# A change to a kernel

A Trainium2 kernel in Tile. Each change is traced through the code before it is run; then its result is given, and at the end why.

## The inputs

From the reference program:

~~~python
D_MODEL = 1024
BATCH = 1
SEQ = 256
DEPTH = 2
D_MIX = D_MODEL
SB_WIDTH = D_MIX // 2
CONV_WIDTH = D_MIX - SB_WIDTH
SB_HEAD_DIM = 64
SB_HEADS = SB_WIDTH // SB_HEAD_DIM
CONV_K = 3
Q_BLOCK = 128
D_FF = 7 * D_MODEL // 2
N_EXPERTS = 8
TOP_K = 2
D_PLE = 256
N_DENSE = (DEPTH + 1) // 2
N_MOE = DEPTH // 2
D_IN_PROJ = 3 * SB_WIDTH + 3 * CONV_WIDTH
EPS = 1e-6
kernel_name = "hybrid_stickbreak_shortconv_moe_ple"
_drawn_inputs = setup_inputs
def setup_inputs(seed: int = 0) -> dict:
    key = jax.random.key(seed)
    ks = jax.random.split(key, 24)
    def nrm(k, shape, scale):
        return jax.random.normal(k, shape, jnp.float32) * scale
    def gain(k, shape):
        return 1.0 + 0.02 * jax.random.normal(k, shape, jnp.float32)
    return {
        "x": nrm(ks[0], (BATCH, SEQ, D_MODEL), 1.0),
        "p": nrm(ks[1], (DEPTH, BATCH, SEQ, D_PLE), 1.0),
        "mix_norm_g": gain(ks[2], (DEPTH, D_MODEL)),
        "w_in": nrm(ks[3], (DEPTH, D_MODEL, D_IN_PROJ), D_MODEL ** -0.5),
        "q_norm_g": gain(ks[4], (DEPTH, SB_HEAD_DIM)),
        "k_norm_g": gain(ks[5], (DEPTH, SB_HEAD_DIM)),
        "conv_w": nrm(ks[6], (DEPTH, CONV_K, CONV_WIDTH), CONV_K ** -0.5),
        "conv_b": nrm(ks[7], (DEPTH, CONV_WIDTH), 0.02),
        "attn_out_g": gain(ks[8], (DEPTH, SB_WIDTH)),
        "conv_out_g": gain(ks[9], (DEPTH, CONV_WIDTH)),
        "w_o": nrm(ks[10], (DEPTH, D_MIX, D_MODEL), D_MIX ** -0.5),
        "ffn_norm_g": gain(ks[11], (DEPTH, D_MODEL)),
        "dense_w1": nrm(ks[12], (N_DENSE, D_MODEL, D_FF), D_MODEL ** -0.5),
        "dense_w3": nrm(ks[13], (N_DENSE, D_MODEL, D_FF), D_MODEL ** -0.5),
        "dense_w2": nrm(ks[14], (N_DENSE, D_FF, D_MODEL), D_FF ** -0.5),
        "router_w": nrm(ks[15], (N_MOE, D_MODEL, N_EXPERTS), D_MODEL ** -0.5),
        "moe_w1": nrm(ks[16], (N_MOE, N_EXPERTS, D_MODEL, D_FF), D_MODEL ** -0.5),
        "moe_w3": nrm(ks[17], (N_MOE, N_EXPERTS, D_MODEL, D_FF), D_MODEL ** -0.5),
        "moe_w2": nrm(ks[18], (N_MOE, N_EXPERTS, D_FF, D_MODEL), D_FF ** -0.5),
        "ple_norm_g": gain(ks[19], (DEPTH, D_MODEL)),
        "ple_gate_w": nrm(ks[20], (DEPTH, D_MODEL, D_MODEL), D_MODEL ** -0.5),
        "ple_proj_w": nrm(ks[21], (DEPTH, D_PLE, D_MODEL), D_PLE ** -0.5),
    }
def setup_inputs(seed=0):
    import zlib
    import numpy as np
    out = dict(_drawn_inputs(seed))
    spreads = {}
    factors = {'q_norm_g': 3.925,
     'k_norm_g': 7.594,
     'attn_out_g': 2.98,
     'conv_out_g': 2.71,
     'ple_norm_g': 29.512,
     'ffn_norm_g': 3.111}
    for name, (base, spread) in spreads.items():
        noise = np.random.default_rng([zlib.crc32(name.encode()), seed]).standard_normal(out[name].shape)
        drawn = base * np.exp(spread * noise) if base else spread * noise
        out[name] = __import__('jax').numpy.asarray(drawn.astype(out[name].dtype))
    for name, factor in factors.items():
        out[name] = (out[name] * factor).astype(out[name].dtype)
    return out
~~~

## The kernel

This version passes the check below. Parts that the changes do not touch are left out, as marked.

~~~python
from contextlib import ExitStack
import concourse.bass as bass
import concourse.tile as tile
from concourse import mybir
from concourse._compat import with_exitstack
F32 = mybir.dt.float32
BF16 = mybir.dt.bfloat16
F32R = mybir.dt.float32r
I32 = mybir.dt.int32
AF = mybir.ActivationFunctionType
ALU = mybir.AluOpType
AX = mybir.AxisListType
PSUM = bass.MemoryType.PSUM
P = 128
D = 1024
S = 256
NT = S // P
KD = D // P
NE = 8
NH = 8
DH = 64
NB = 7
PART = 1024
NPART = 5
LOADS = (9, 14)
EMB = 2
EPS = 1e-6
G_MIX, G_FFN, G_PLE = 0, 16, 32
G_ATT, G_CONV = 48, 56
C_W, C_B = 64, 88
G_Q, G_K = 96, 98
ROUTER = 100
NPAR = 164
C_ID, C_LT, C_IOTA, C_E = 0, 128, 256, 384
NCONST = 448
@with_exitstack
def trunk(ctx: ExitStack, tc: tile.TileContext, a, out):
    nc = tc.nc
    pool = lambda name, bufs=1, **k: ctx.enter_context(tc.tile_pool(name=name, bufs=bufs, **k))
    const = pool("const")
    state = pool("state")
    rawp = pool("rawp", 14)
    wp = pool("wp", NPART)
    xp = pool("xp", 1)
    small = pool("small", 2)
    junkp = pool("junkp", 1)
    acc = pool("acc", 4, space=PSUM)
    mm = pool("mm", 2, space=PSUM)
    tp = pool("tp", 2, space=PSUM)
    tc.keep_in_program_order(nc.scalar.preload_act_table_set("natural_log_exp_and_others"))
    par = const.tile([P, NPAR], F32, name="par")
    nc.sync.dma_start(par, a["par"])
    cst = const.tile([P, NCONST], F32, name="cst")
    ident = cst[:, C_ID:C_ID + P]
    lt = cst[:, C_LT:C_LT + P]
    iota = cst[:, C_IOTA:C_IOTA + P]
    elow = cst[:, C_E:C_E + 64].rearrange("p (e f) -> p e f", f=NE)
    mhalf = const.tile([P, 8], F32, name="mhalf")
    nc.vector.memset(mhalf, -0.5)
    gtr = const.tile([P, P], F32R, name="gtr")
    onesr = const.tile([P, P], F32R, name="onesr")
    one1 = const.tile([P, 1], F32, name="one1")
    nc.vector.memset(one1, 1.0)
    gqk = const.tile([P, 2], F32, name="gqk")
    nc.vector.scalar_tensor_tensor(gqk, par[:, G_Q:G_Q + 2], 0.125, par[:, G_K:G_K + 2],
                                   op0=ALU.mult, op1=ALU.mult)
    h = [state.tile([P, D], F32, name=f"h{t}") for t in range(NT)]
    def load(src, w=2048, n=1):
        raw = rawp.tile([P, w], F32, tag="raw", name="raw")
        for i in range(n):
            cs = slice(i * w // n, (i + 1) * w // n)
            nc.sync.dma_start(raw[:, cs], src[:, cs])
        return raw
    def split(raw, w=PART, pieces=1, eng=nc.vector):
        wh = wp.tile([P, w], F32R, tag="wh", name="wh")
        wl = wp.tile([P, w], F32R, tag="wl", name="wl")
        n = w // pieces
        for i in range(pieces):
            cs = slice(i * n, (i + 1) * n)
            nc.scalar.copy(wh[:, cs], raw[:, cs])
            eng.tensor_sub(wl[:, cs], raw[:, cs], wh[:, cs].bitcast(F32))
        return wh, wl
    def emb(l):
        return [(a["pT"][l].rearrange("p k s -> p (k s)"), S), (a["w_p"][l], D)]
    plan = []
    for l in range(2):
        plan += [(a["w_in"][l, j, hf], 512 if j < 3 else S) for j in range(6) for hf in range(2)]
        plan += [(a["w_o"][l, n, i], 512) for i in range(2) for n in range(2)]
        for e in range(1 if l == 0 else NE):
            up = [a[n] if l == 0 else a[n][e] for n in (("d_w1", "d_w3") if l == 0 else ("m_w1", "m_w3"))]
            dn = a["d_w2"] if l == 0 else a["m_w2"][e]
            plan += [[(w[b, hf], 512) for w in up for hf in range(2)] + [(dn[b, hf], D) for hf in range(2)]
                     + (emb(l) if (l, e, b) in ((0, 0, NB - 2), (1, NE - 1, EMB - 1)) else [])
                     for b in range(NB)]
        plan += [(a["w_g"][l, n, hf], 512) for n in range(2) for hf in range(2)]
    flat = []
    late = []
    for i, x in enumerate(plan):
        if isinstance(x, list):
            flat += x[:4] + late
            late = x[4:]
            if i + 1 == len(plan) or not isinstance(plan[i + 1], list):
                flat += late
                late = []
        else:
            flat.append(x)
    plan = flat
    parts = [(x, c) for x in plan for c in range(-(-x[0].shape[-1] // PART))]
    ready = []
    raws = {}
    used = [0]
    pieces = [2]
    ahead = [NPART]
    def loads(upto):
        for i in range(len(ready), min(upto, len(parts))):
            (src, n), c = parts[i]
            if i not in raws:
                w = src.shape[-1]
                raw = load(src, w, 2 if i < 4 else 1)
                for j in range(-(-w // PART)):
                    raws[i + j] = raw[:, j * PART:min(w, (j + 1) * PART)]
    def prepare(upto, eng=nc.vector):
        loads(upto)
        while len(ready) < min(upto, len(parts)):
            i = len(ready)
            n = parts[i][0][1]
            raw = raws.pop(i)
            ready.append([x.rearrange("p (k n) -> p k n", n=n) for x in split(raw, raw.shape[-1], pieces[0], eng)])
    def weights(src=None, n=None, once=False, keep=0):
        if src is not None:
            width = src.shape[-1]
            raw = load(src, width)
            pw = min(width, PART)
            p = [[x.rearrange("p (k n) -> p k n", n=n) for x in split(raw[:, c:c + pw], pw)]
                 for c in range(0, width, pw)]
        else:
            (src, n), _ = parts[used[0]]
            i0, m = used[0], -(-src.shape[-1] // PART)
            used[0] += m
            prepare(max(i0 + m, i0 + ahead[0] - keep))
            p = ready[i0:i0 + m]
            ready[i0:i0 + m] = [None] * m
        kp = p[0][0].shape[1]
        seen = set()
        def at(k):
            c = k // kp
            if once and c not in seen:
                seen.add(c)
                if c:
                    prepare(i0 + c + ahead[0])
            return [x[:, k % kp, :] for x in p[c]]
        return at
    def mm3(ps, lh, ll, rh, rl, start, stop):
        nc.tensor.matmul(ps, ll, rh, start=start, stop=False)
        nc.tensor.matmul(ps, lh, rl, start=False, stop=False)
        nc.tensor.matmul(ps, lh, rh, start=False, stop=stop)
    def rstd(dst, ss, n):
        ms = small.tile(list(ss.shape), F32, tag="ms", name="ms")
        nc.vector.tensor_scalar(ms, ss, 1.0 / n, EPS, op0=ALU.mult, op1=ALU.add)
        nc.gpsimd.tensor_tensor(dst, ms, mhalf[:, 0:ss.shape[-1]], op=ALU.pow)
    class TokenRstd:
        def __init__(self, src=None):
            self.src = src or h
            self.ss = small.tile([P, 2, NT], F32, tag="ss", name="ss")
            self.r = None
        def part(self, n):
            for t in range(NT):
                junk = junkp.tile([P, 512], BF16, tag="junk", name="junk")
                nc.scalar.activation(junk, self.src[t][:, n * 512:(n + 1) * 512], AF.Square,
                                     accum_out=self.ss[:, n, t:t + 1])
        def done(self):
            nc.vector.tensor_add(self.ss[:, 0, :], self.ss[:, 0, :], self.ss[:, 1, :])
            self.r = small.tile([P, NT], F32, tag="r", name="r")
            rstd(self.r, self.ss[:, 0, :], D)
    def scaled_split(dh, dl, src, g):
        nc.scalar.activation(dh, src, AF.Identity, scale=g)
        nc.vector.scalar_tensor_tensor(dl, src, g, dh.bitcast(F32), op0=ALU.mult, op1=ALU.subtract)
    def x_tiles(raw=False):
        return [rawp.tile([P, KD, S], F32R, tag="raw", name=n) if raw else xp.tile([P, KD, S], F32R, tag=n, name=n)
                for n in ("xh", "xl")]
    class Transposed:
        def __init__(self, g0, other=(mm, "mm"), raw=False, src=None):
            self.g0, self.other, self.src = g0, other, src or h
            self.h, self.l = x_tiles(raw)
            self.rs = TokenRstd(self.src)
        def step(self, k):
            pts = []
            for kk, (pl, tag) in enumerate(((tp, "t"), self.other)):
                pts.append(pl.tile([P, 512], F32, tag=tag, name="pt"))
                for t in range(NT):
                    nc.tensor.transpose(pts[kk][:, t * P:(t + 1) * P],
                                        self.src[t][:, (k + kk) * P:(k + kk + 1) * P], ident)
            for kk in range(2):
                scaled_split(self.h[:, k + kk, :], self.l[:, k + kk, :], pts[kk][:, 0:S],
                             par[:, self.g0 + k + kk:self.g0 + k + kk + 1])
        def rest(self):
            self.step(4)
            self.step(6)
            if ahead[0] < NPART:
                ahead[0] = NPART
                prepare(used[0] - 2 + NPART)
            self.rs.part(0)
            self.rs.part(1)
            self.rs.done()
    def run(chunks, between=()):
        between = dict(between)
        for i, c in enumerate(chunks):
            c()
            for f in between.get(i, ()):
                f()
    def gemm_tokens(xh, xl, k0s, pss, done, srcs=None, first=False, final=False):
        chunks = []
        held = {}
        def chunk(i, t, ks=range(4)):
            if t == 0 and 0 in ks:
                held[i] = weights(*((srcs[i], 512) if srcs is not None else ()))
            if i == 0 and t == 0 and 0 in ks:
                held["ps"] = pss()
            ts = slice(t * P, (t + 1) * P)
            for k in ks:
                kk = k0s[i] + k
                mm3(held["ps"][t], xh[:, kk, ts], xl[:, kk, ts], *held[i](k),
                    start=(i == 0 and k == 0), stop=(i == len(k0s) - 1 and k == 3))
            if i == len(k0s) - 1 and 3 in ks:
                done(t, held["ps"][t])
        def halves(i, t):
            if i == 0:
                held["c"] = [held["ps"][t], *pss(1)]
            for c in range(2):
                cs = slice(c * S, (c + 1) * S)
                ps = held["c"][c][:, 0:S]
                for k in range(4):
                    kk = k0s[i] + k
                    mm3(ps, xh[:, kk, t * P:(t + 1) * P], xl[:, kk, t * P:(t + 1) * P], *[x[:, cs] for x in held[i](k)],
                        start=(i == 0 and k == 0), stop=(i == len(k0s) - 1 and k == 3))
                if i == len(k0s) - 1:
                    done(t, [ps, ps], (c,))
        def both(i):
            for k in range(4):
                for t in range(NT):
                    chunk(i, t, (k,))
        for i in range(len(k0s)):
            if i == 0 and first:
                chunks += [lambda: both(0), lambda: None]
                continue
# ... lines 246 to 249 left out
    def banks(name, pl=acc, tag="acc"):
        return lambda n=NT: [pl.tile([P, 512], F32, tag=tag, name=name) for _ in range(n)]
    def mixer(l, xt, after):
        with tc.tile_pool(name="att", bufs=2) as ap, tc.tile_pool(name="att1", bufs=1) as a1:
            if l == 0:
                xh, xl = x_tiles()
                rs = TokenRstd()
                xsq = rawp.tile([P, KD, S], F32, tag="raw", name="xsq")
                raw = rawp.tile([P, 4, 512], F32, tag="raw", name="raw")
                xr = rawp.tile([P, KD, S], F32, tag="raw", name="xr")
                ready.extend([wp.tile([P, 2, 512], F32R, tag=n, name=n) for n in ("wh", "wl")] for _ in range(2))
                src = plan[0][0].rearrange("p (k n) -> p k n", n=512)
                for k in range(4):
                    nc.sync.dma_start(xr[:, k, :], a["xT"][:, k, :])
# ... lines 264 to 277 left out
            qk = rawp.tile([P, 2, 4, S], F32, tag="raw", name="qk")
            qT, kT = qk[:, 0], qk[:, 1]
            vg = {}
            def v_g():
                if not vg:
                    t = rawp.tile([P, 2, 1024], F32, tag="raw", name="vg")
                    vg["v"] = t[:, 0].rearrange("p (t d) -> p t d", t=NT)
                    vg["g"] = t[:, 1].rearrange("p (c s) -> p c s", c=4)
                return vg["v"], vg["g"]
            qn = rawp.tile([P, 2 * NT, 512], F32, tag="raw", name="qn")
            def tokens_in():
                pq = tp.tile([P, 512], F32, tag="t", name="pq")
                for t in range(NT):
                    nc.tensor.matmul(pq[:, t:t + 1], xsq[:, 0, t * P:(t + 1) * P], one1, start=True, stop=True)
                rs.r = small.tile([P, NT], F32, tag="r", name="r")
                rstd(rs.r, pq[:, 0:NT], D)
                nc.sync.dma_start(cst, a["cst"])
            def consts():
                gt = rawp.tile([P, P], F32, tag="raw", name="gt")
                nc.sync.dma_start(gt, a["gt"])
                nc.gpsimd.tensor_copy(gtr, gt)
                nc.gpsimd.tensor_copy(onesr, one1.broadcast_to([P, P]))
            def load_h():
                for t in range(NT):
                    nc.sync.dma_start(h[t], a["x"][t])
            def qkv_done(j):
                def done(t, ps):
# ... lines 305 to 310 left out
                    s8 = small.tile([P, NH], F32, tag="s8", name="s8")
                    nc.vector.reduce_sum(s8, n.rearrange("p (a d) -> p a d", d=DH), axis=AX.X)
                    r8 = small.tile([P, NH], F32, tag="r8", name="r8")
# ... lines 314 to 319 left out
            def head_T(j, t):
                def go():
                    pt = tp.tile([P, 512], F32, tag="t", name="pt")
                    n = qn[:, j * NT + t, :]
                    for c in range(4):
                        nc.tensor.transpose(pt[:, c * P:(c + 1) * P], n[:, c * P:(c + 1) * P], ident)
                    pv = pt.rearrange("p (c q) -> p c q", q=P)
                    if j == 0:
                        nc.vector.tensor_copy(qT[:, :, t * P:(t + 1) * P], pv)
                    else:
                        nc.scalar.activation(kT[:, :, t * P:(t + 1) * P], pv, AF.Identity, scale=gqk[:, l:l + 1])
                return go
            rbc = a1.tile([P, S], F32, tag="rbc", name="rbc")
            r2bc = a1.tile([P, S], F32, tag="r2bc", name="r2bc")
            def spread():
                rb = a1.tile([P, NT, P], F32, tag="bs", name="rb")
                prb = tp.tile([P, 512], F32, tag="t", name="prb")
                for t in range(NT):
                    nc.vector.tensor_scalar(rb[:, t, :], onesr.bitcast(F32), rs.r[:, t:t + 1], None, op0=ALU.mult)
                    nc.tensor.matmul(prb[:, t * P:(t + 1) * P], rb[:, t, :], ident, start=True, stop=True)
                nc.scalar.copy(rbc, prb[:, 0:S])
                nc.scalar.activation(r2bc, prb[:, 0:S], AF.Square)
            mh, ml = x_tiles(True)
            sqs = [a1.tile([P, S], F32, tag=f"sqs{i}", name="sqs") for i in range(2)]
            def mixed(i, k, src):
                gcol = (G_ATT, G_CONV)[i] + l * 4 + k
                scaled_split(mh[:, i * 4 + k, :], ml[:, i * 4 + k, :], src, par[:, gcol:gcol + 1])
                if k == 0:
                    nc.scalar.activation(sqs[i], src, AF.Square)
                else:
                    sq = ap.tile([P, S], F32, tag="sqk", name="sqk", bufs=1)
                    nc.scalar.activation(sq, src, AF.Square)
                    nc.gpsimd.tensor_add(sqs[i], sqs[i], sq)
            mask = lt.rearrange("p (o q) -> p o q", o=1).broadcast_to([P, 2, P])
            hd = {}
            def two(i):
                return [(i + j, slice(j * DH, (j + 1) * DH)) for j in range(2)]
            def scores(i):
                zs = [acc.tile([P, 512], F32, tag="acc", name="z") for _ in range(2)]
# ... lines 359 to 363 left out
                tt = [ap.tile([P, 384], F32, tag="tt", name="tt", bufs=6) for _ in range(2)]
                for j in range(2):
# ... lines 366 to 368 left out
                    sp = ap.tile([P, 3, P], F32, tag="sp", name="sp", bufs=2)
# ... lines 370 to 372 left out
                    sph = ap.tile([P, 3, P], F32R, tag="sph", name="sph")
                    nc.scalar.copy(sph, sp)
                    spl = ap.tile([P, 3, P], F32R, tag="spl", name="spl")
# ... lines 376 to 378 left out
            def weigh(i):
                sph, spl, lb = hd[i]
                later = acc.tile([P, 512], F32, tag="acc", name="later")
# ... lines 382 to 391 left out
            def values(i):
                v = vg["v"]
                po = tp.tile([P, 512], F32, tag="t", name="po")
                w = [hd.pop(j) for j, _ in two(i)]
                for j, hs in two(i):
                    nc.tensor.matmul(po[hs, 0:S], v[:, 0, j * DH:(j + 1) * DH],
                                     w[j - i].rearrange("p c q -> p (c q)")[:, 0:S], start=True, stop=False)
                for j, hs in two(i):
                    nc.tensor.matmul(po[hs, P:S], v[:, 1, j * DH:(j + 1) * DH], w[j - i][:, 2, :],
                                     start=False, stop=True)
                mixed(0, i // 2, po[:, 0:S])
            held = {}
            def conv_chunk(j, c):
                if c % 2 == 0:
                    held["w"] = weights()
                ps = mm.tile([P, 512], F32, tag="mm", name="pu")
# ... lines 408 to 417 left out
                else:
                    bs = a1.tile([P, S], F32, tag="bs", name="bs")
                    nc.vector.tensor_mul(bs, ps[:, 0:S], rbc)
                    cv = ap.tile([P, S], F32, tag="cv", name="cv")
# ... lines 422 to 433 left out
            for j in range(3):
                cs = gemm_tokens(xh, xl, (0, 4), banks("pj"), qkv_done(j), first=(l == 0 and j == 0))
                chunks += cs
            for j in range(3):
# ... lines 438 to 455 left out
            if l:
                put(8, lambda: tc.keep_in_program_order(
                    nc.scalar.preload_act_table_set("natural_log_exp_and_others")))
            run(chunks, between)
            rm = [None, None]
            wait = []
            def part_rstd(i):
                pss_ = tp.tile([P, 512], F32, tag="t", name="pss")
                for t in range(NT):
                    nc.tensor.matmul(pss_[:, t:t + 1], sqs[i][:, t * P:(t + 1) * P], one1,
                                     start=True, stop=True)
                rm[i] = small.tile([P, NT], F32, tag=f"rm{i}", name="rm")
                rstd(rm[i], pss_[:, 0:NT], 512)
                while wait:
                    wait.pop(0)()
            def out_done(i, n):
                def done(t, ps):
                    def add():
                        hn = h[t][:, n * 512:(n + 1) * 512]
                        nc.vector.scalar_tensor_tensor(hn, ps, rm[i][:, t:t + 1], hn, op0=ALU.mult, op1=ALU.add)
                    if rm[i] is None:
                        wait.append(add)
                    else:
                        add()
                return done
# ... lines 481 to 493 left out
    def hidden_T(m, fp):
        pt = tp.tile([P, 512], F32, tag="t", name="pt")
        for c in range(4):
            nc.tensor.transpose(pt[:, c * P:(c + 1) * P], m[:, c * P:(c + 1) * P], ident)
        th = fp.tile([P, 4, P], F32R, tag="th", name="th")
        tl = fp.tile([P, 4, P], F32R, tag="tl", name="tl")
        pv = pt.rearrange("p (c q) -> p c q", q=P)
        nc.scalar.copy(th, pv)
        nc.vector.tensor_sub(tl, pv, th.bitcast(F32))
        return th, tl
    def dense(l, xt, fill, nxt):
        with tc.tile_pool(name="ffn", bufs=4) as fp:
            xh, xl = xt.h, xt.l
            accs = [[None] * 2 for _ in range(NT)]
            def down_part(b, hf, hts, w, n, t):
                if accs[t][n] is None:
                    accs[t][n] = acc.tile([P, 512], F32, tag="acc", name="y")
                th, tl = hts[t]
                for c in range(2):
                    mm3(accs[t][n], th[:, hf * 2 + c, :], tl[:, hf * 2 + c, :],
                        *[x[:, n * 512:(n + 1) * 512] for x in w(c)],
                        start=(b == 0 and hf == 0 and c == 0),
                        stop=(b == NB - 1 and hf == 1 and c == 1))
            def down(b, hf, hts):
                w = weights()
                for n in range(2):
                    for t in range(NT):
                        down_part(b, hf, hts, w, n, t)
            prev = None
            for b in range(NB):
                ss = {}
                ms = {}
                def gate_done(t, ps):
                    ss[t] = fp.tile([P, 512], F32, tag="s", name="s", bufs=2)
                    nc.scalar.activation(ss[t], ps, AF.Silu, scale=xt.rs.r[:, t:t + 1])
                def up_done(t, ps):
                    ms[t] = fp.tile([P, 512], F32, tag="m", name="m", bufs=2)
                    nc.vector.scalar_tensor_tensor(ms[t], ps, xt.rs.r[:, t:t + 1], ss[t],
                                                   op0=ALU.mult, op1=ALU.mult)
                c1 = gemm_tokens(xh, xl, (0, 4), banks("p1", mm, "mm"), gate_done)
                c3 = gemm_tokens(xh, xl, (0, 4), banks("p3", mm, "mm"), up_done)
                between = {}
                if b == 0:
                    between[0] = [xt.rest]
                elif b == 1:
                    between[0] = [lambda ms=first: prev.extend(hidden_T(ms[t], fp) for t in range(NT))]
                run(c1 + c3, between)
                if b == 0:
                    first, prev = ms, []
                    continue
                down(b - 1, 0, prev)
                hts = [hidden_T(ms[0], fp)]
                down(b - 1, 1, prev)
                if b == NB - 1:
                    fill[0]()
                hts.append(hidden_T(ms[1], fp))
                prev = hts
            for f in fill[1:]:
                f()
            w = [weights(), weights()]
            x = None
            for n in range(2):
                for t in range(NT):
                    for hf in range(2):
                        down_part(NB - 1, hf, prev, w[hf], n, t)
                    if n == 1:
                        if x is None:
# ... lines 561 to 566 left out
    class Parts:
        def __init__(self):
            self.x = {}
        def half(self, n):
            if n not in self.x:
                self.x[n] = rawp.tile([P, 2, NT, 512], F32R, tag="raw", name="hx")
        def part(self, n, t):
            self.half(n)
            hh, hl = self.x[n][:, 0, t, :], self.x[n][:, 1, t, :]
            hn = h[t][:, n * 512:(n + 1) * 512]
            nc.scalar.copy(hh, hn)
            nc.vector.tensor_sub(hl, hn, hh.bitcast(F32))
        def block(self, k, t):
            return [self.x[k // 4][:, i, t, k % 4 * P:(k % 4 + 1) * P] for i in (1, 0)]
    class Route:
        def __init__(self, l):
            self.l = l
            self.rs = TokenRstd()
            self.split = Parts()
            self.split.half(0)
            self.split.half(1)
            self.hT = xp.tile([P, KD, S], F32, tag="xh", name="hT")
            self.lg = [mm.tile([P, 512], F32, tag="mm", name="plg") for _ in range(NT)]
            self.rg = const.tile([P, KD, NE], F32, tag="rg", name="rg")
            nc.vector.tensor_mul(self.rg, par[:, ROUTER:ROUTER + 64].rearrange("p (k e) -> p k e", e=NE),
                                 par[:, G_FFN + l * 8:G_FFN + l * 8 + 8]
                                 .rearrange("p (k o) -> p k o", o=1).broadcast_to([P, KD, NE]))
            self.bits = const.tile([P, 2, P], BF16, tag="bits", name="bits")
            nc.vector.tensor_copy(self.bits[:, 0, :], lt)
            nc.vector.tensor_copy(self.bits[:, 1, :], onesr.bitcast(F32))
        def half(self, n, t):
            pt = tp.tile([P, 4, P], F32, tag="t", name="pt")
            for k in range(4):
                nc.tensor.transpose(pt[:, k, :], h[t][:, (n * 4 + k) * P:(n * 4 + k + 1) * P], ident)
            ts = slice(t * P, (t + 1) * P)
            if t == 0:
                nc.scalar.copy(self.hT[:, n * 4:n * 4 + 4, ts], pt)
            else:
                nc.vector.tensor_copy(self.hT[:, n * 4:n * 4 + 4, ts], pt)
        def step(self, k):
            self.half(0, k // 2)
        def logits(self, n, t):
            for k in range(n * 4, n * 4 + 4):
                nc.tensor.matmul(self.lg[t][:, 0:NE], self.hT[:, k, t * P:(t + 1) * P], self.rg[:, k, :],
                                 start=(k == 0), stop=(k == KD - 1))
        def choose(self, mp, rp):
            self.mp, self.rp = mp, rp
            sh4 = [P, NT, NE, NE]
            lg = rp.tile([P, NT, NE], F32, tag="lg", name="lg")
            nc.scalar.copy(lg[:, 0, :], self.lg[0][:, 0:NE])
            nc.vector.tensor_copy(lg[:, 1, :], self.lg[1][:, 0:NE])
            own = lg.rearrange("p t (e o) -> p t e o", o=1).broadcast_to(sh4)
            oth = lg.rearrange("p t (o f) -> p t o f", o=1).broadcast_to(sh4)
            big = rp.tile(sh4, F32, tag="big", name="big")
            eq = rp.tile(sh4, F32, tag="eq", name="eq")
            nc.vector.tensor_tensor(eq, oth, own, op=ALU.is_equal)
            nc.vector.tensor_tensor(big, oth, own, op=ALU.is_gt)
            eqf = eq.rearrange("p t e f -> p t (e f)")
            nc.vector.tensor_mul(eqf, eqf, cst[:, C_E:C_E + 64].rearrange("p (o x) -> p o x", o=1)
                                 .broadcast_to([P, NT, 64]))
            nc.vector.tensor_add(big, big, eq)
            rank = rp.tile([P, NT, NE], F32, tag="rank", name="rank")
            nc.vector.reduce_sum(rank, big, axis=AX.X)
            sel = mp.tile([P, NT, NE], F32, tag="sel", name="sel")
            selb = rp.tile([P, NT, NE], BF16, tag="selb", name="selb")
            nc.vector.tensor_single_scalar(selb, rank, 1.5, op=ALU.is_lt)
            nc.vector.tensor_single_scalar(sel, rank, 1.5, op=ALU.is_lt)
            pp = tp.tile([P, 512], F32, tag="t", name="ppos")
            ltb, oneb = self.bits[:, 0, :], self.bits[:, 1, :]
            nc.tensor.matmul(pp[:, 0:8], ltb, selb[:, 0, :], start=True, stop=True)
            nc.tensor.matmul(pp[:, 8:16], ltb, selb[:, 1, :], start=True, stop=False)
            nc.tensor.matmul(pp[:, 8:16], oneb, selb[:, 0, :], start=False, stop=True)
            nc.tensor.matmul(pp[:, 16:24], oneb, selb[:, 0, :], start=True, stop=False)
            nc.tensor.matmul(pp[:, 16:24], oneb, selb[:, 1, :], start=False, stop=True)
            pos = mp.tile([P, NT, NE], F32, tag="pos", name="pos")
            nc.vector.tensor_copy(pos.rearrange("p t e -> p (t e)"), pp[:, 0:16])
            self.sel, self.pos, self.lgs, self.cnts = sel, pos, lg, pp
        def counts(self):
            cmax = self.rp.tile([P, 1], F32, tag="cmax", name="cmax")
            nc.vector.reduce_max(cmax, self.cnts[:, 16:24], axis=AX.X)
            self.cnt = self.mp.tile([P, 1], I32, tag="cnt", name="cnt")
            nc.vector.tensor_copy(self.cnt, cmax)
        def gates(self):
            mp, rp, r, lg = self.mp, self.rp, self.rs.r, self.lgs
            bc = lambda c: c.rearrange("p (t o) -> p t o", o=1).broadcast_to([P, NT, NE])
            self.r = mp.tile([P, NT], F32, tag="rk", name="rk")
            nc.vector.tensor_copy(self.r, r)
            nc.vector.tensor_mul(lg, lg, bc(r))
            top = rp.tile([P, NT], F32, tag="top", name="top")
            nc.vector.reduce_max(top, lg, axis=AX.X)
            gate = mp.tile([P, NT, NE], F32, tag="gate", name="gate")
            nc.vector.tensor_sub(gate, lg, bc(top))
            nc.scalar.activation(gate, gate, AF.Exp)
            nc.vector.tensor_mul(gate, gate, self.sel)
            den = rp.tile([P, NT], F32, tag="den", name="den")
            nc.vector.reduce_sum(den, gate, axis=AX.X)
            nc.vector.reciprocal(den, den)
            nc.vector.tensor_mul(gate, gate, bc(den))
            self.gate = gate
    class Gather:
        def __init__(self, rt, pos, es, mp, parts, raw):
            self.rt, self.n, self.mp, self.parts = rt, len(es), mp, parts
            self.sl = mp.tile([P, NT, self.n, P], F32R, tag="sl", name="sl")
            for t in range(NT):
                for i, e in enumerate(es):
                    nc.vector.tensor_scalar(self.sl[:, t, i, :], iota, pos[:, t, e], rt.sel[:, t, e],
                                            op0=ALU.is_equal, op1=ALU.mult)
            self.h, self.l = x_tiles(raw)
        def step(self, k, pl=tp, tag="t", apart=False):
            w = self.n * P
            pts = []
            for kk in range(2):
                if apart or not pts:
                    pt = pl.tile([P, 512], F32, tag=tag, name="pg")
                pts.append(pt[:, 0:w] if apart else pt[:, kk * S:kk * S + w])
                i = 0
                for t in range(NT):
                    for src in self.parts.block(k + kk, t):
                        nc.tensor.matmul(pts[kk], src,
                                         self.sl[:, t, :, :].rearrange("p i s -> p (i s)"),
                                         start=(i == 0), stop=(i == 2 * NT - 1))
                        i += 1
            for kk in range(2):
                gc = G_FFN + self.rt.l * 8 + k + kk
                scaled_split(self.h[:, k + kk, 0:w], self.l[:, k + kk, 0:w], pts[kk],
                             par[:, gc:gc + 1])
        def slots(self, i):
            pt = tp.tile([P, 512], F32, tag="t", name="psl")
            sl = [self.sl[:, t, i, :].bitcast(F32) for t in range(NT)]
            for t in range(NT):
                nc.tensor.transpose(pt[:, t * P:(t + 1) * P], sl[t], ident)
            for t in range(NT):
                nc.tensor.matmul(pt[:, S:S + 1], sl[t], self.rt.r[:, t:t + 1], start=(t == 0), stop=(t == NT - 1))
            slT = self.mp.tile([P, S], F32R, tag="slT", name="slT")
            rk = self.mp.tile([P, 1], F32, tag="rslot", name="rslot")
            nc.scalar.copy(rk, pt[:, S:S + 1])
            nc.scalar.copy(slT, pt[:, 0:S])
            return slT, rk
    def expert_up(ws, b, g, i, rk, fp):
        ts = slice(i * P, (i + 1) * P)
        st = {}
        def chunk(j, hf):
            if hf == 0:
                st[j] = mm.tile([P, 512], F32, tag="mm", name="pe")
# ... lines 711 to 715 left out
            if hf == 1:
                if j == 0:
                    st["s"] = fp.tile([P, 512], F32, tag="s", name="s")
                    nc.scalar.activation(st["s"], st[0], AF.Silu, scale=rk())
                else:
                    st["m"] = fp.tile([P, 512], F32, tag="m", name="m")
                    nc.vector.scalar_tensor_tensor(st["m"], st[1], rk(), st["s"], op0=ALU.mult, op1=ALU.mult)
        return [lambda j=j, hf=hf: chunk(j, hf) for j in range(2) for hf in range(2)], st
    def expert_down(w2, b, ht, ys):
        st = []
        def chunk(hf):
            if hf == 0:
                st.extend(ht())
            if b == 0 and hf == 0:
                ys.extend(acc.tile([P, 512], F32, tag="acc", name="y") for _ in range(2))
            th, tl = st
            w = weights(w2(b, hf), D) if w2 else weights(once=True)
            for c in range(2):
                for n in range(2):
                    mm3(ys[n], th[:, hf * 2 + c, :], tl[:, hf * 2 + c, :],
                        *[x[:, n * 512:(n + 1) * 512] for x in w(c)],
                        start=(b == 0 and hf == 0 and c == 0), stop=(b == NB - 1 and hf == 1 and c == 1))
        return [lambda: chunk(0), lambda: chunk(1)]
    def y_split(ys, y, n):
        if not y:
            t = rawp.tile([P, 2, D], F32R, tag="raw", name="y")
            y.extend((t[:, 0], t[:, 1]))
        ns = slice(n * 512, (n + 1) * 512)
        nc.scalar.copy(y[0][:, ns], ys[n])
        nc.vector.tensor_sub(y[1][:, ns], ys[n], y[0][:, ns].bitcast(F32))
    def combine(hin, hout, y, slT, gcol, n, pl=tp, tag="t", late=None):
        ns = slice(n * 512, (n + 1) * 512)
        for t in range(NT):
            pc = pl.tile([P, 512], F32, tag=tag, name="pc")
            nc.tensor.matmul(pc, slT[:, t * P:(t + 1) * P], y[1][:, ns], start=True, stop=False)
            nc.tensor.matmul(pc, slT[:, t * P:(t + 1) * P], y[0][:, ns], start=False, stop=True)
            add = (lambda t=t, pc=pc: nc.vector.scalar_tensor_tensor(
                hout[t][:, ns], pc, gcol(t), hin[t][:, ns], op0=ALU.mult, op1=ALU.add))
            if late is None:
                add()
            else:
                late.append(add)
    class Moe:
        def __init__(self, rt, m1, mp):
            self.rt, self.m1, self.mp, self.out = rt, m1, mp, None
        def pair(self, p, parts):
            return Gather(self.rt, self.rt.pos, [slice(e, e + 1) for e in (2 * p, 2 * p + 1)], self.mp,
                          parts, p % 2 == 1)
        def route(self):
            mp, rt = self.mp, self.rt
            n = len(ready)
            rt.logits(0, 0)
            rt.logits(0, 1)
            rt.rs.part(0)
            prepare(n + 1)
            rt.half(1, 0)
            rt.half(1, 1)
            rt.logits(1, 0)
            rt.logits(1, 1)
            rt.split.part(1, 0)
            rt.split.part(1, 1)
            loads(n + 2 * LOADS[1])
            rt.choose(self.m1, self.m1)
            g = self.pair(0, rt.split)
            rt.counts()
            rt.rs.part(1)
            rt.rs.done()
            prepare(n + 2)
            for i, k in enumerate(range(0, KD, 2)):
                g.step(k, *((acc, "acc") if i % 2 else (tp, "t")), apart=True)
            rt.gates()
            return g
        def main(self, first, fill):
            mp, rt = self.mp, self.rt
            col = lambda e: slice(e, e + 1)
            g = {0: first}
            sT = {}
            ys = {e: [] for e in range(NE)}
            yp = {e: [] for e in range(NE)}
            ht = None
            split = None
            def back(e, n, **where):
                if self.out is None:
                    t = rawp.tile([P, NT, D], F32, tag="raw", name="hout")
                    self.out = [t[:, 0], t[:, 1]]
                combine(self.out if e else h, self.out, yp[e], sT[e][0], lambda t: rt.gate[:, t, col(e)], n, **where)
            for e in range(NE):
                for b in range(NB):
                    up, st = expert_up(None, b, g[e // 2], e % 2, lambda: sT[e][1], mp)
                    pe_, pb = (e, b - 1) if b else (e - 1, NB - 1)
                    dn = expert_down(None, pb, lambda: ht, ys[pe_]) if pe_ >= 0 else ()
                    up[0]()
                    more = e % 2 == 1 and e < NE - 1
                    if more and b == 4:
                        split = Parts()
                        split.part(0, 0)
                        split.part(0, 1)
                    if more and b == 5:
                        split.part(1, 0)
                        split.part(1, 1)
                    if (e, b) == (0, 1):
                        ht = hidden_T(ht, mp)
                    if b == 0:
                        sT[e] = g[e // 2].slots(e % 2)
                    up[1]()
                    if b == 1 and e:
                        back(e - 1, 0)
                    up[2]()
                    if b == 1 and e:
                        back(e - 1, 1)
                    up[3]()
                    if more:
                        if b == 4:
                            g[e // 2 + 1] = self.pair(e // 2 + 1, split)
                        elif b > 4:
                            g[e // 2 + 1].step((b - 5) * 4)
                            g[e // 2 + 1].step((b - 5) * 4 + 2)
                    if dn:
                        dn[0]()
                    ht = hidden_T(st["m"], mp) if dn else st["m"]
                    if dn:
                        dn[1]()
                        if (e, b) == (NE - 1, EMB):
                            for f in fill:
                                f()
                        if pb == NB - 1:
                            y_split(ys[pe_], yp[pe_], 0)
                            y_split(ys[pe_], yp[pe_], 1)
            e = NE - 1
            ahead[0] = 1
            def down(w, hf, n):
                for c in range(2):
                    mm3(ys[e][n], ht[0][:, hf * 2 + c, :], ht[1][:, hf * 2 + c, :],
                        *[x[:, n * 512:(n + 1) * 512] for x in w(c)], start=False, stop=(hf == 1 and c == 1))
            w = weights()
            down(w, 0, 0)
            down(w, 0, 1)
            w = weights()
            prepare(used[0] + 1)
            for n in range(2):
                down(w, 1, n)
                y_split(ys[e], yp[e], n)
            prepare(used[0] + 2, nc.gpsimd)
            late = []
            back(e, 0)
            back(e, 1, pl=acc, tag="acc", late=late)
            return late
        def over(self):
            rt, mp = self.rt, self.mp
            pos2 = self.m1.tile([P, NT, NE], F32, tag="pos2", name="pos2")
            nc.vector.tensor_single_scalar(pos2, rt.pos, float(-P), op=ALU.add)
            split = Parts()
            for n in range(2):
                for t in range(NT):
                    split.part(n, t)
            with tc.For_i(0, NE, 1) as e:
                ce = bass.ds(e, 1)
                g = Gather(rt, pos2, [ce], mp, split, False)
                for k in range(0, KD, 2):
                    g.step(k)
                slT, rk = g.slots(0)
                ys, y = [], []
                w = lambda name: (lambda b, hf: a[name][ce, b, hf].rearrange("o p n -> (o p) n"))
                for b in range(NB):
                    up, st = expert_up([w("m_w1"), w("m_w3")], b, g, 0, lambda: rk, mp)
                    run(up)
                    ht = hidden_T(st["m"], mp)
                    run(expert_down(w("m_w2"), b, lambda: ht, ys))
                for n in range(2):
                    y_split(ys, y, n)
                    combine(self.out, self.out, y, slT, lambda t: rt.gate[:, t, ce], n)
    def embedding(srcs=None):
        st = {}
        def go(t, n):
            if not st:
                st["pp"] = rawp.tile([P, NT, D], F32, tag="raw", name="pp")
                st["p"], st["w"] = [weights(*x) for x in srcs] if srcs else (weights(), weights(keep=1))
            ts = slice(t * P, (t + 1) * P)
            ns = slice(n * 512, (n + 1) * 512)
            ps = mm.tile([P, 512], F32, tag="mm", name="ppp")
            for k in range(2):
                mm3(ps, *[x[:, ts] for x in st["p"](k)], *[x[:, ns] for x in st["w"](k)],
                    start=(k == 0), stop=(k == 1))
            nc.scalar.copy(st["pp"][:, t, ns], ps)
        return [lambda t=t, n=n: go(t, n) for t in range(NT) for n in range(2)], lambda: st["pp"]
    def gated_embedding(l, pp, xt, p2, nxt=None, src=None):
        def done(n):
            def f(t, ps, part=range(2)):
                for c in part:
                    cs = slice(n * 512 + c * S, n * 512 + (c + 1) * S)
                    sg = p2.tile([P, S], F32, tag="sm"[c], name="sg")
                    src_ = ps[c] if isinstance(ps, list) else ps[:, c * S:(c + 1) * S]
                    nc.scalar.activation(sg, src_, AF.Sigmoid, scale=xt.rs.r[:, t:t + 1])
                    nc.vector.tensor_mul(sg, sg, pp()[:, t, cs])
                    if l == 0:
                        nc.vector.tensor_add(h[t][:, cs], h[t][:, cs], sg)
                    else:
                        nc.vector.tensor_add(sg, sg, xt.src[t][:, cs])
                        nc.sync.dma_start(out[t][:, cs], sg)
            return f
        c = []
        for n in range(2):
            c += gemm_tokens(xt.h, xt.l, (0, 4), banks("pgate"), done(n),
                             None if src is None else [src[n, 0], src[n, 1]], final=(l == 1 and n == 1))
        between = {0: [xt.rest]}
        res = {}
        if nxt is not None:
            def make():
                res["x"] = nxt()
                res["x"].step(0)
            between[6] = [make, lambda: res["x"].step(2)]
        run(c, between)
        return res.get("x")
    with tc.manual_schedule(engines={mybir.EngineType.PE}):
        ffn = mixer(0, None, lambda: Transposed(G_FFN, (acc, "acc")))
        prep, pp = embedding()
        xt = dense(0, ffn, prep, lambda: Transposed(G_PLE, raw=True))
        with tc.tile_pool(name="ple2", bufs=2) as p2:
            mix = gated_embedding(0, pp, xt, p2, lambda: Transposed(G_MIX + 8))
        rt = mixer(1, mix, lambda: Route(1))
        rt.split.part(0, 0)
        rt.split.part(0, 1)
        with tc.tile_pool(name="moe1", bufs=1) as m1, tc.tile_pool(name="moe2", bufs=2) as mp:
            prep, pp = embedding()
            moe = Moe(rt, m1, mp)
            pieces[0] = 1
            def last(pp, src=None, late=()):
                xt = Transposed(G_PLE + 8, src=moe.out)
                xt.step(0)
                xt.step(2)
                for f in late:
                    f()
                gated_embedding(1, pp, xt, mp, None, src)
            with tc.manual_schedule(engines={mybir.EngineType.Activation, mybir.EngineType.DVE}):
                loads(len(ready) + 2 * LOADS[0])
                late = moe.main(moe.route(), prep)
                ahead[0] = 3
                last(pp, late=late)
            n = nc.values_load(rt.cnt[0:1, 0:1], min_val=0, max_val=S)
            with tc.If(n > P):
                moe.over()
                prep, pp = embedding(emb(1))
                run(prep)
                last(pp, a["w_g"][1])
def _layout(inp):
    import numpy as np
    f = {k: np.asarray(v) for k, v in inp.items()}
    c = np.ascontiguousarray
    def rows(w, kb, nb):
        lead = w.shape[:-2]
        k, n = w.shape[-2:]
        w = w.reshape(*lead, k // (kb * P), kb, P, n // nb, nb)
        i = len(lead)
        w = w.transpose(*range(i), i + 3, i, i + 2, i + 1, i + 4)
        return c(w.reshape(*lead, n // nb, k // (kb * P), P, kb * nb))
    def down(w):
        lead = w.shape[:-2]
        w = w.reshape(*lead, NB, 2, 2, P, D)
        i = len(lead)
        return c(w.transpose(*range(i), i, i + 1, i + 3, i + 2, i + 4).reshape(*lead, NB, 2, P, 2 * D))
    w_in = np.empty((2, 6, 2, P, 2048), np.float32)
    w_in[:, 0:3] = rows(f["w_in"][:, :, 0:1536], 4, 512)
    w_in[:, 3:6] = rows(f["w_in"][:, :, 1536:], 8, 256).reshape(2, 3, 2, P, 2048)
    par = np.empty((P, NPAR), np.float32)
    col = lambda g, n: g.reshape(2, n, P).transpose(2, 0, 1).reshape(P, 2 * n)
    par[:, G_MIX:G_MIX + 16] = col(f["mix_norm_g"], 8)
    par[:, G_FFN:G_FFN + 16] = col(f["ffn_norm_g"], 8)
    par[:, G_PLE:G_PLE + 16] = col(f["ple_norm_g"], 8)
    par[:, G_ATT:G_ATT + 8] = col(f["attn_out_g"], 4)
    par[:, G_CONV:G_CONV + 8] = col(f["conv_out_g"], 4)
    par[:, C_W:C_W + 24] = f["conv_w"].reshape(2, 3, 4, P).transpose(3, 0, 1, 2).reshape(P, 24)
    par[:, C_B:C_B + 8] = col(f["conv_b"], 4)
    par[:, G_Q:G_Q + 2] = np.concatenate([f["q_norm_g"], f["q_norm_g"]], 1).T
    par[:, G_K:G_K + 2] = np.concatenate([f["k_norm_g"], f["k_norm_g"]], 1).T
    par[:, ROUTER:ROUTER + 64] = f["router_w"][0].reshape(8, P, NE).transpose(1, 0, 2).reshape(P, 64)
    i = np.arange(P)
    cst = np.zeros((P, NCONST), np.float32)
    cst[:, C_ID:C_ID + P] = i[:, None] == i[None]
    cst[:, C_LT:C_LT + P] = i[:, None] < i[None]
    cst[:, C_IOTA:C_IOTA + P] = i[None]
    e = np.arange(NE)
    cst[:, C_E:C_E + 64] = (e[None, :] < e[:, None]).reshape(1, 64)
    return {
# ... lines 999 to 1015 left out
def kernel(**inputs):
# ... lines 1017 to 1021 left out
    aps = {n: nc.dram_tensor(n, v.shape, mybir.dt.from_np(v.dtype), kind="ExternalInput").ap()
           for n, v in arrays.items()}
    out = nc.dram_tensor("out", (NT, P, D), F32, kind="ExternalOutput").ap()
# ... lines 1025 to 1029 left out
~~~

## The check

Each version is built for the chip and then run in the instruction-level simulator with its race detector on. The run must end, and the outputs must be finite and agree with the reference within bounds. A version can fail by a data race, a semaphore race, a deadlock, NaN or inf, wrong values, a read of memory that it has not written, or a refusal by the build. The simulator fills memory that was never written with NaN and refuses most reads of bytes that still belong to an earlier tile. Tile gives a tile its slot at its first write; tiles of one tag take their slots in the order in which the code first writes them, while other ready work may be reordered; a deadlock over slots is found when the kernel is built.

## Change 1, to the kernel above

~~~diff
--- before.py
+++ after.py
@@ -23,7 +23,6 @@
 PART = 1024
 NPART = 5
 LOADS = (9, 14)
-EMB = 2
 EPS = 1e-6
 G_MIX, G_FFN, G_PLE = 0, 16, 32
 G_ATT, G_CONV = 48, 56
@@ -86,11 +85,12 @@
     for l in range(2):
         plan += [(a["w_in"][l, j, hf], 512 if j < 3 else S) for j in range(6) for hf in range(2)]
         plan += [(a["w_o"][l, n, i], 512) for i in range(2) for n in range(2)]
+        plan += emb(l) if l else []
         for e in range(1 if l == 0 else NE):
             up = [a[n] if l == 0 else a[n][e] for n in (("d_w1", "d_w3") if l == 0 else ("m_w1", "m_w3"))]
             dn = a["d_w2"] if l == 0 else a["m_w2"][e]
             plan += [[(w[b, hf], 512) for w in up for hf in range(2)] + [(dn[b, hf], D) for hf in range(2)]
-                     + (emb(l) if (l, e, b) in ((0, 0, NB - 2), (1, NE - 1, EMB - 1)) else [])
+                     + (emb(l) if (l, b) == (0, NB - 2) else [])
                      for b in range(NB)]
         plan += [(a["w_g"][l, n, hf], 512) for n in range(2) for hf in range(2)]
     flat = []
@@ -609,7 +609,7 @@
             for k in range(n * 4, n * 4 + 4):
                 nc.tensor.matmul(self.lg[t][:, 0:NE], self.hT[:, k, t * P:(t + 1) * P], self.rg[:, k, :],
                                  start=(k == 0), stop=(k == KD - 1))
-        def choose(self, mp, rp):
+        def choose(self, mp, rp, fill):
             self.mp, self.rp = mp, rp
             sh4 = [P, NT, NE, NE]
             lg = rp.tile([P, NT, NE], F32, tag="lg", name="lg")
@@ -631,6 +631,7 @@
             selb = rp.tile([P, NT, NE], BF16, tag="selb", name="selb")
             nc.vector.tensor_single_scalar(selb, rank, 1.5, op=ALU.is_lt)
             nc.vector.tensor_single_scalar(sel, rank, 1.5, op=ALU.is_lt)
+            fill()
             pp = tp.tile([P, 512], F32, tag="t", name="ppos")
             ltb, oneb = self.bits[:, 0, :], self.bits[:, 1, :]
             nc.tensor.matmul(pp[:, 0:8], ltb, selb[:, 0, :], start=True, stop=True)
@@ -761,7 +762,7 @@
         def pair(self, p, parts):
             return Gather(self.rt, self.rt.pos, [slice(e, e + 1) for e in (2 * p, 2 * p + 1)], self.mp,
                           parts, p % 2 == 1)
-        def route(self):
+        def route(self, fill):
             mp, rt = self.mp, self.rt
             n = len(ready)
             rt.logits(0, 0)
@@ -770,12 +771,14 @@
             prepare(n + 1)
             rt.half(1, 0)
             rt.half(1, 1)
+            fill[0]()
             rt.logits(1, 0)
             rt.logits(1, 1)
             rt.split.part(1, 0)
             rt.split.part(1, 1)
             loads(n + 2 * LOADS[1])
-            rt.choose(self.m1, self.m1)
+            rt.choose(self.m1, self.m1, lambda: run(fill[1:3]))
+            fill[3]()
             g = self.pair(0, rt.split)
             rt.counts()
             rt.rs.part(1)
@@ -785,7 +788,7 @@
                 g.step(k, *((acc, "acc") if i % 2 else (tp, "t")), apart=True)
             rt.gates()
             return g
-        def main(self, first, fill):
+        def main(self, first):
             mp, rt = self.mp, self.rt
             col = lambda e: slice(e, e + 1)
             g = {0: first}
@@ -835,9 +838,6 @@
                     ht = hidden_T(st["m"], mp) if dn else st["m"]
                     if dn:
                         dn[1]()
-                        if (e, b) == (NE - 1, EMB):
-                            for f in fill:
-                                f()
                         if pb == NB - 1:
                             y_split(ys[pe_], yp[pe_], 0)
                             y_split(ys[pe_], yp[pe_], 1)
@@ -884,7 +884,7 @@
                 for n in range(2):
                     y_split(ys, y, n)
                     combine(self.out, self.out, y, slT, lambda t: rt.gate[:, t, ce], n)
-    def embedding(srcs=None):
+    def embedding(srcs=None, pl=mm, tag="mm"):
         st = {}
         def go(t, n):
             if not st:
@@ -892,7 +892,7 @@
                 st["p"], st["w"] = [weights(*x) for x in srcs] if srcs else (weights(), weights(keep=1))
             ts = slice(t * P, (t + 1) * P)
             ns = slice(n * 512, (n + 1) * 512)
-            ps = mm.tile([P, 512], F32, tag="mm", name="ppp")
+            ps = pl.tile([P, 512], F32, tag=tag, name="ppp")
             for k in range(2):
                 mm3(ps, *[x[:, ts] for x in st["p"](k)], *[x[:, ns] for x in st["w"](k)],
                     start=(k == 0), stop=(k == 1))
@@ -936,7 +936,7 @@
         rt.split.part(0, 0)
         rt.split.part(0, 1)
         with tc.tile_pool(name="moe1", bufs=1) as m1, tc.tile_pool(name="moe2", bufs=2) as mp:
-            prep, pp = embedding()
+            prep, pp = embedding(None, acc, "acc")
             moe = Moe(rt, m1, mp)
             pieces[0] = 1
             def last(pp, src=None, late=()):
@@ -948,7 +948,7 @@
                 gated_embedding(1, pp, xt, mp, None, src)
             with tc.manual_schedule(engines={mybir.EngineType.Activation, mybir.EngineType.DVE}):
                 loads(len(ready) + 2 * LOADS[0])
-                late = moe.main(moe.route(), prep)
+                late = moe.main(moe.route(prep))
                 ahead[0] = 3
                 last(pp, late=late)
             n = nc.values_load(rt.cnt[0:1, 0:1], min_val=0, max_val=S)
~~~

### Trace

1. The hunks, in order.
 - `EMB` goes.
 - `plan` gets `emb(l)` after layer 1's `w_o`. The block condition becomes `(l, b) == (0, NB - 2)`.
 - `choose` takes `fill` and calls it before `ppos`.
 - `route` takes `fill`. It calls `fill[0]` after `rt.half(1, 1)`, `fill[1:3]` inside `choose`, and `fill[3]` after it.
 - `main` loses its `fill` and the calls at `(NE - 1, EMB)`.
 - `embedding` takes `pl, tag`; the layer 1 call passes `acc`, `"acc"`. The last call becomes `moe.main(moe.route(prep))`.
 - Touched: `raw` slots (14), `wh`/`wl` slots (5 each), `acc` banks (4), and the order of `parts`.

2. Names and arity. `choose` has one printed caller, `route`, which passes `lambda: run(fill[1:3])`. `run` is a function of `trunk`, defined before the call, and it calls each entry of the slice. `prep` is the list of four lambdas for (t, n) = (0,0), (0,1), (1,0), (1,1), so indices 0, 1, 2 and 3 are each called once. The local name `pp` in `choose` does not hide `embedding`'s closure, because `pp()` reads `st["pp"]`. All printed uses of `EMB` are removed. `main` still returns `late`.

3. Plan order. `emb(l)` yields tuples, so the flattening takes `flat.append(x)`. The pending `late` list is empty there, since layer 0's was flushed before `w_g`. Let E be the first part after layer 1's `w_o`. `pT` is 2·256 = 512 wide, one part (E). `w_p` is 2048 wide, two parts (E+1, E+2). Expert 0 starts at E+3. The consumer asks in the same order: `weights()` for `pT`, `weights(keep=1)` for `w_p`, then expert blocks. For layer 0, e is only 0, so the shortened condition picks the same block. At the end `w_g` follows the last `w2`, as the consumer takes them. Does every consumer after the mixer see its own source? Yes: the only one moved is `embedding`, moved in both lists.

4. Shapes in `weights`. For `pT`, `kp` = 512/256 = 2, so k = 0 and 1 both come from p[0]. For `w_p` each part is [P, 1, 1024], `kp` = 1, and k = 1 comes from p[1]. Splitting a 512-wide part with `pieces` = 2 gives 256-column copies, and with 1 a single one; both cover it.

5. `wp` slots. The mixer's final lines are partly left out. With `ahead` = 5, the last `w_o` call has i0 = E−2 and prepares up to E+3, so n = E+3 and the embedding parts are ready.
 - `prepare(n + 1)` splits E+3, making E..E+3 live, four of five.
 - `fill[0]`, first call: i0 = E, `prepare(E+5)` splits E+4, five of five.
 - Second call: i0 = E+1, `max(E+3, E+1+5-1)` = E+5, nothing new. Without `keep=1` it would have asked for E+6, a sixth tile, while E+2 had not been read.
 - `prepare(n + 2)` is E+5, nothing to do.
 - Expert 0's first call has i0 = E+3 and prepares to E+8, if the left-out lines of `expert_up` call `weights()` with its defaults. E+5..E+7 need the slots of E..E+2, whose last matmuls are in `fill[3]`, earlier in PE order.
 If n were smaller, the `weights()` calls would raise `ready` to the same E+5.

6. `raw` slots: can the early `pp` block a first write? `loads(len(ready) + 18)` fetches E+3, E+5, .., E+19: nine. The first half tile of `rt.split` makes ten. The mixer's `mh` and `ml`, until PE ends `w_o`, make twelve. `pp` is thirteen and the second half tile fourteen, so even before release they fit. Splitting E+4 frees one raw. `loads(n + 28)` goes to E+30, adding E+21..E+29, five more. Thirteen raws, two half tiles and `pp` are sixteen against fourteen, so two loads stay pending. Does anything ahead of the release need them? Pair 0's gather has `raw` false and writes `xp`; it reads both half tiles and ends in `route`, which returns two slots. The splits until then need only E+3 and E+4, already loaded. The DMAs wait on `sync`, which carries no other work for `route`. The pending loads therefore get slots.

7. Later `raw` use. `pp` now lives through all eight experts. By (1,0) the old prefetch range is consumed, since expert 0 has 84 parts, and a load request in code runs at most about `ahead` = 5 parts ahead, three raws. A middle trip, (3,4): three raws, `pp`, `hout`, a `y`, two half tiles, and two odd-pair gather tiles, ten. At (5,5), with pair 3's raw gather beside its half tiles, the count is again about ten, or eleven with an overlapping `y`. Loads hoisted by the scheduler cannot pass an earlier-written tile of their tag, so the ACT-written tiles keep their place. At the end `Transposed` uses `xp`. No cycle forms.

8. PSUM. `rt.lg` holds both `mm` banks from `Route.__init__` until `choose` copies them. `fill[0]` runs before the last `logits`, so an `mm` tile there would wait on a copy behind it in PE order; the `acc` argument is what prevents it. The mixer's output banks in `acc` are released by its `add` instructions, which precede. Each `ppp` is one bank, started at k = 0, stopped at k = 1, then released by `nc.scalar.copy`. Four chunks use at most four banks; `g.step` with `acc` and `ys` at (0,1) come later in PE order.

9. The manual order on PE, ACT and DVE. PE in `route`: the first two `logits` calls, four transposes per half, chunk 0, the last two `logits` calls, chunks 1 and 2, `ppos`, chunk 3, gather. ACT at chunk 0 copies E+4 into `wh`, whose raw is loaded, then copies `ps` into `pp` after the matmuls. The later `split.part` and `lg` copies depend on nothing after them. `fill()` sits before `ppos` takes its `tp` bank, and the chunks take no `tp` bank. Chunk 3 comes between `choose` and `rt.counts()`, while `ppos` still occupies one bank; chunk 3 uses `acc`, so `cnts` is undisturbed. Every dependency points backwards in program order.

10. Data and the overflow path. `pp` depends on `p` and `ple_proj` only, not on `h`, so the earlier time gives the same values. Reading comes in `gated_embedding` through `pp()[:, t, cs]`, after all four copies. Under `tc.If`, `embedding(emb(1))` keeps `mm` and its own `pp`; `rt.lg` is dead there. Operands keep dtype and memory; PE writes PSUM and ACT evacuates, which the Trainium skill's PSUM page allows.

11. Weighing. No certain fault was found. The riskiest new access is `fill[0]` taking a bank while `lg` holds `mm`; `embedding(None, acc, "acc")` closes it. The sixth `wh`/`wl` tile is kept out by `keep=1`, and the long-lived `pp` leaves `raw` room. What remains is the mixer's unseen ending. The forecast is that the version passes.

Verdict before the run: it passes the check (chance of passing: 88 in 100).

### Result

The version passed the check. It also gave the right result on a Trainium2 chip.

## Why change 1 passed

A near version deadlocked:

~~~text
DeadlockException: Deadlock detected!
Tile ppp_4828 (needed by I-4829, InstMatmult from kernel.py::154) is waiting for a slot of tag 'mm' of pool 'mm' (bufs=2); all of that tag's slots are held by plg_4702, plg_4703.
If the tiles on a line above must be live at the same time, raise bufs= for their tag or give some of them another tag.
  line 1025, in kernel: with tile.TileContext(nc) as tc:
~~~

From that version to this one:

~~~diff
--- before.py
+++ after.py
@@ -885,5 +885,5 @@
                     y_split(ys, y, n)
                     combine(self.out, self.out, y, slT, lambda t: rt.gate[:, t, ce], n)
-    def embedding(srcs=None):
+    def embedding(srcs=None, pl=mm, tag="mm"):
         st = {}
         def go(t, n):
@@ -893,5 +893,5 @@
             ts = slice(t * P, (t + 1) * P)
             ns = slice(n * 512, (n + 1) * 512)
-            ps = mm.tile([P, 512], F32, tag="mm", name="ppp")
+            ps = pl.tile([P, 512], F32, tag=tag, name="ppp")
             for k in range(2):
                 mm3(ps, *[x[:, ts] for x in st["p"](k)], *[x[:, ns] for x in st["w"](k)],
@@ -937,5 +937,5 @@
         rt.split.part(0, 1)
         with tc.tile_pool(name="moe1", bufs=1) as m1, tc.tile_pool(name="moe2", bufs=2) as mp:
-            prep, pp = embedding()
+            prep, pp = embedding(None, acc, "acc")
             moe = Moe(rt, m1, mp)
             pieces[0] = 1
~~~

The easiest place to break is the first early chunk. In `route`, `fill[0]()` stands after `rt.logits(0, 0)` and `rt.logits(0, 1)`, whose matmuls have already written both `plg` tiles, and before `rt.logits(1, 0)` and `rt.logits(1, 1)`. `mm = pool("mm", 2, space=PSUM)` has two slots. The copies that read `self.lg` stand later, in `choose`, and wait for the second logits; PE follows program order under `manual_schedule`.

With `ps = mm.tile(...)` the chunk needs a third `mm` slot, and the logits whose copies would free one stand behind it. The near version's message says this: `ppp_4828` waits while `plg_4702, plg_4703` hold all of tag `mm`.

The passing version draws the tile from `pl.tile([P, 512], F32, tag=tag, name="ppp")` with `embedding(None, acc, "acc")`. `acc` has four slots, and the four chunks take at most four, each freed by `nc.scalar.copy(st["pp"][:, t, ns], ps)`. The overflow path keeps the `mm` default, after `plg` is dead. The deciding rule, that a tile waits until a slot of its tag is free, comes from the message and the code.

The trace in hindsight. Step 8 decided it, and named the same line that the near version lacked. Its words "holds both `mm` banks from Route.__init__" are false: the slots are taken at the first write, in `rt.logits(0, 0)` and `rt.logits(0, 1)`. Step 7's list at (3,4) has two false items. Its "a `y`" is false, because `back(e - 1, 1)` finishes with it at b = 1. Its "two half tiles" is false, because the second one is first written by `split.part(1, 0)` at b = 5. The list sums to eight, not ten; at (5,5) both half tiles are live but no `y` is, and the sum is nine. Both stay under fourteen. Step 5 rests on left-out lines in `expert_up` and at the mixer's end; its recounted totals hold. The passing result settles the doubts over `wp` slots, `raw` slots and the mixer's ending for this version. The variant without `keep=1` was not run.

To carry over. When work is moved earlier in a hand-ordered PE stream, list the tiles already written and not yet read at the new place, and check that the moved work's PSUM tag still has a slot without needing any later instruction.
